# A change to a kernel

A Trainium2 kernel in Tile. Each change is traced through the code before it is run; then its result is given, and at the end why.

## The inputs

From the reference program:

~~~python
D_MODEL = 1024
BATCH = 1
SEQ = 512
DEPTH = 4
GRID_W = 64
CTX_LEN = 256
N_MIXERS = 3
HEAD_DIM = 64
WA_HEADS = D_MODEL // HEAD_DIM
WA_KV_HEADS = WA_HEADS // 4
WA_GROUP = WA_HEADS // WA_KV_HEADS
WINDOW = 128
BLOCK = 128
DA_HEADS = D_MODEL // (2 * HEAD_DIM)
D_FF = 128 * ((8 * D_MODEL // 3 + 127) // 128)
CONV_W = 3
ROPE_BASE = 10000.0
EPS = 1e-6
F32 = jnp.float32
kernel_name = "hybrid_interleaved_dit_trunk"
_drawn_inputs = setup_inputs
def setup_inputs(seed: int = 0) -> dict:
    key = jax.random.key(seed)
    ks = iter(jax.random.split(key, 256))
    def nrm(shape, scale):
        return jax.random.normal(next(ks), shape, F32) * scale
    def gain(n):
        return 1.0 + nrm((n,), 0.02)
    D = D_MODEL
    p = {}
    p["x"] = nrm((BATCH, SEQ, D), 1.0)
    p["c"] = nrm((BATCH, D), 1.0)
    p["ctx"] = nrm((BATCH, CTX_LEN, D), 1.0)
    p["c_ctx"] = nrm((D,), 1.0)
    for i in range(DEPTH):
        kind = i % N_MIXERS
        pre = "l%d_" % i
        p[pre + "ada_w"] = nrm((D, 6 * D), 0.5 * D ** -0.5)
        p[pre + "ada_b"] = nrm((6 * D,), 0.02)
        p[pre + "norm1"] = gain(D)
        p[pre + "norm2"] = gain(D)
        if kind == 0:
            p[pre + "sc_in"] = nrm((D, 3 * D), D ** -0.5)
            p[pre + "sc_conv"] = nrm((CONV_W, D), CONV_W ** -0.5)
            p[pre + "sc_out"] = nrm((D, D), D ** -0.5)
        elif kind == 1:
            p[pre + "wa_qkv"] = nrm((D, (WA_HEADS + 2 * WA_KV_HEADS) * HEAD_DIM), D ** -0.5)
            p[pre + "wa_qnorm"] = gain(HEAD_DIM)
            p[pre + "wa_knorm"] = gain(HEAD_DIM)
            p[pre + "wa_sink"] = nrm((WA_HEADS,), 0.5)
            p[pre + "wa_out"] = nrm((WA_HEADS * HEAD_DIM, D), (WA_HEADS * HEAD_DIM) ** -0.5)
        else:
            p[pre + "da_qkv"] = nrm((D, 3 * D), D ** -0.5)
            p[pre + "da_qnorm"] = gain(HEAD_DIM)
            p[pre + "da_knorm"] = gain(HEAD_DIM)
            p[pre + "da_lq1"] = nrm((HEAD_DIM,), 0.1)
            p[pre + "da_lk1"] = nrm((HEAD_DIM,), 0.1)
            p[pre + "da_lq2"] = nrm((HEAD_DIM,), 0.1)
            p[pre + "da_lk2"] = nrm((HEAD_DIM,), 0.1)
            p[pre + "da_subln"] = gain(2 * HEAD_DIM)
            p[pre + "da_out"] = nrm((D, D), D ** -0.5)
        p[pre + "ffn_up"] = nrm((D, 2 * D_FF), D ** -0.5)
        p[pre + "ffn_conv_w"] = nrm((CONV_W, D_FF), CONV_W ** -0.5)
        p[pre + "ffn_conv_b"] = nrm((D_FF,), 0.02)
        p[pre + "ffn_down"] = nrm((D_FF, D), D_FF ** -0.5)
    return p
def setup_inputs(seed=0):
    import zlib
    import numpy as np
    out = dict(_drawn_inputs(seed))
    spreads = {}
    factors = {'l0_norm1': 3.896,
     'l0_norm2': 8.0,
     'l0_ffn_conv_b': 8.0,
     'l1_ada_b': 2.936,
     'l1_norm1': 8.0,
     'l1_norm2': 8.0,
     'l1_wa_qnorm': 8.0,
     'l1_wa_knorm': 8.0,
     'l1_wa_sink': 8.0,
     'l1_ffn_conv_b': 24.05,
     'l2_norm1': 30.78,
     'l2_norm2': 22.522,
     'l2_da_qnorm': 39.249,
     'l2_da_knorm': 45.543,
     'l2_da_lq1': 16.773,
     'l2_da_lk1': 3.392,
     'l2_da_lq2': 64.0,
     'l2_da_lk2': 5.394,
     'l2_da_subln': 64.0,
     'l2_ffn_conv_b': 32.589,
     'l3_norm1': 5.43,
     'l3_norm2': 64.0,
     'l3_ffn_conv_b': 64.0}
    for name, (base, spread) in spreads.items():
        noise = np.random.default_rng([zlib.crc32(name.encode()), seed]).standard_normal(out[name].shape)
        drawn = base * np.exp(spread * noise) if base else spread * noise
        out[name] = jnp.asarray(drawn.astype(out[name].dtype))
    for name, factor in factors.items():
        out[name] = (out[name] * factor).astype(out[name].dtype)
    return out
~~~

## The kernel

This version passes the check below. Parts that the changes do not touch are left out, as marked.

~~~python
import math
from contextlib import ExitStack
import concourse.bass as bass
import concourse.tile as tile
from concourse import mybir
from concourse.masks import make_identity
F32 = mybir.dt.float32
F32R = mybir.dt.float32r
AF = mybir.ActivationFunctionType
ALU = mybir.AluOpType
AX = mybir.AxisListType
PSUM = bass.MemoryType.PSUM
P = 128
D = 1024
KC = D // P
SEQ = 512
CTX = 256
TOK = SEQ + CTX
D_FF = 2816
NF = D_FF // P
DEPTH = 4
HD = 64
EPS = 1e-6
LAM_INIT = 0.8 - 0.6 * math.exp(-0.3 * 2)
LAT = (0, SEQ, 0)
H0, H1 = (0, SEQ // 2, 0), (0, SEQ // 2, SEQ // 2)
CTXS = (1, CTX, 0)
REGIONS = (CTXS, LAT)
OFF = {0: 0, 1: SEQ}
def parts_of(regions):
    return [q for r in regions for q in ((H0, H1) if r is LAT else (r,))]
GRP = 2
class Trunk:
    def __init__(self, tc, A, out, stop=None):
        self.tc, self.nc, self.A, self.out, self.stop = tc, tc.nc, A, out, stop
        self.xside = "left"
    def plan_weights(self):
        A = self.A
# ... lines 39 to 76 left out
    def _fetch(self):
        i = len(self.wraw)
        raw = self.wpool.tile([P, D], F32, name=f"wr{i}", tag="wr", bufs=self.WR)
        self.nc.sync.dma_start(raw, self.wplan[i])
        self.wraw.append(raw)
    def _split(self):
        i = len(self.wready)
        raw = self.wraw[i]
        hi = self.wpool.tile([P, D], F32R, name=f"wh{i}", tag="wh", bufs=self.WS)
        lo = self.wpool.tile([P, D], F32R, name=f"wl{i}", tag="wl", bufs=self.WS)
        self.nc.scalar.copy(hi, raw)
        self.nc.vector.tensor_tensor(lo, raw, hi.bitcast(F32), ALU.subtract)
        self.wready.append((hi, lo))
        self.wraw[i] = None
    def get_w(self, src):
        i = self.wpos
        while len(self.wraw) < min(len(self.wplan), i + self.LR):
            self._fetch()
        while len(self.wready) < min(len(self.wplan), i + self.LA + 1):
            self._split()
        assert self.wplan[i] is src or repr(self.wplan[i]) == repr(src)
        self.wpos += 1
        r = self.wready[i]
        self.wready[i] = None
        return r
    def ps(self, name):
        return self.pp.tile([P, 1024], F32, name=name, tag="ps", bufs=2)
    def pb(self, name):
        return self.pp.tile([P, 512], F32, name=name, tag="pb", bufs=4)
    def pt(self, name):
        return self.pp.tile([P, 512], F32, name=name, tag="pb", bufs=4)
    def small(self, n, name):
        return self.cp.tile([P, n], F32, name=name, tag=f"sm{n}", bufs=8)
    def ntmp(self, name, dt=F32):
        return self.cp.tile([P, SEQ], dt, name=name, tag="nt", bufs=4)
    def mm3(self, ps, wh, wl, xh, xl, first, last):
        mm = self.nc.tensor.matmul
        mm(ps, wh, xh, start=first, stop=False)
        mm(ps, wh, xl, start=False, stop=False)
        mm(ps, wl, xh, start=False, stop=last)
    def tr(self, out, x):
        self.nc.tensor.transpose(out.bitcast(F32R), x, self.identr)
    def rstd(self, v, src, n, width):
        nc = self.nc
        nc.vector.tensor_scalar(v, src, 1.0 / width, EPS, ALU.mult, ALU.add)
        r = self.small(n, "rstd")
        nc.gpsimd.tensor_tensor(r, v, self.mhalf[:, :n], ALU.pow)
        return r
    def bcast_cols(self, ps, r, n):
        for t in range(n):
            self.nc.tensor.matmul(ps[:, t * P:(t + 1) * P], r[:, t:t + 1].to_broadcast([P, P]), self.ident,
                                  start=True, stop=True)
    def setup(self, es):
        tc, nc, A = self.tc, self.nc, self.A
        self.cp = cp = es.enter_context(tc.tile_pool(name="const", bufs=1))
        self.pp = es.enter_context(tc.tile_pool(name="psum", bufs=1, space=PSUM))
        self.WR, self.WS = 3, 5
        self.wpool = es.enter_context(tc.tile_pool(name="w", bufs=1))
        pk = cp.tile([P, self.A["pack"].shape[1]], F32, name="pack")
        nc.sync.dma_start(pk, self.A["pack"])
        pos = 0
        def take(*dims):
            nonlocal pos
            n = math.prod(dims)
            v = pk[:, pos:pos + n]
            pos += n
            if len(dims) == 2:
                return v.rearrange("p (a b) -> p a b", b=dims[1])
            return v
        craw = take(KC, 2)
        self.cpair = cp.tile([P, KC, 2], F32, name="csilu")
        nc.scalar.activation(self.cpair, craw, AF.Silu)
        self.ident = cp.tile([P, P], F32, name="ident")
        make_identity(nc, self.ident)
        self.identr = cp.tile([P, P], F32R, name="identr")
        nc.vector.tensor_copy(self.identr, self.ident)
        self.ones = cp.tile([P, P], F32, name="ones")
        nc.gpsimd.memset(self.ones, 1.0)
        self.mhalf = cp.tile([P, 8], F32, name="mhalf")
# ... lines 156 to 165 left out
        for l in range(DEPTH):
            for s in ((0, 1) if l < 3 else (0,)):
                self.mods[l, s] = cp.tile([P, 6, KC], F32, name=f"mod{l}_{s}")
        hL = [cp.tile([P, SEQ], F32, name=f"hL{k}") for k in range(KC)]
        self.hC2 = [cp.tile([P, 2, CTX], F32, name=f"hC{k}") for k in range(KC // 2)]
        hC = [self.hC2[k // 2][:, k % 2, :] for k in range(KC)]
        self.h = {0: hL, 1: hC}
    def load_h(self):
        for k in range(KC):
            self.nc.sync.dma_start(self.h[1][k], self.A["ctx"][k])
        for k in range(KC):
            self.nc.sync.dma_start(self.h[0][k], self.A["x"][k])
    def ada_vecs(self, l, m):
        return (0, 1) if l < 2 or (l == 2 and m < 2) else (0,)
    def ada_first(self, m):
        nc = self.nc
        acc = self.ps(f"adaf{m}")
        for k in range(KC):
            raw = self.wpool.tile([P, D], F32, name=f"adaf{m}_{k}", tag="wr", bufs=self.WR)
            nc.sync.dma_start(raw, self.A["l0_ada_w"][k, m])
            for j in (0, 512):
                nc.tensor.matmul(acc[0:2, j:j + 512], self.cpair[:, k, :], raw[:, j:j + 512], start=k == 0, stop=k == KC - 1)
        yield
        row = self.adap.tile([2, D], F32, name=f"adar{m}", tag="acc0", bufs=2)
        nc.vector.tensor_copy(row, acc[0:2, :])
        pst = self.pb(f"adat{m}")[:, :2 * KC]
        for j in range(KC):
            nc.tensor.transpose(pst[:, 2 * j:2 * j + 2], row[:, j * P:(j + 1) * P], self.ident[0:2, 0:2])
        pv = pst.rearrange("p (k v) -> p v k", v=2)
        for v in (0, 1):
            nc.vector.tensor_tensor(self.mods[0, v][:, m, :], pv[:, v, :], self.ada_b[0][:, m, :], ALU.add)
        yield
    def ada_mod(self, l, m):
        nc = self.nc
        vecs = self.ada_vecs(l, m)
        acc = {v: self.adap.tile([P, D], F32, name=f"acc{l}_{m}_{v}", tag=f"acc{v}", bufs=2 - v) for v in vecs}
        for k in range(KC):
            raw = self.wpool.tile([P, D], F32, name=f"adaw{l}_{m}_{k}", tag="wr", bufs=self.WR)
            nc.sync.dma_start(raw, self.A[f"l{l}_ada_w"][k, m])
            for v in vecs:
                c = self.cpair[:, k, v:v + 1]
                if k == 0:
                    nc.scalar.activation(acc[v], raw, AF.Copy, scale=c)
                else:
                    nc.vector.scalar_tensor_tensor(acc[v], raw, c, acc[v], ALU.mult, ALU.add)
            yield
        for v in vecs:
            nc.gpsimd.partition_all_reduce(acc[v], acc[v], P, bass.bass_isa.ReduceOp.add)
            i = (l * 6 + m) * 2 + v
            nc.gpsimd.dma_start(self.arow[i:i + 1, :], acc[v][0:1, :])
            col = self.small(KC, "acol")
            nc.gpsimd.dma_start(col, self.arow[i].rearrange("(k p) -> p k", p=P))
            nc.vector.tensor_tensor(self.mods[l, v][:, m, :], col, self.ada_b[l][:, m, :], ALU.add)
        yield
    def ada_run(self, which):
        for l, m in which:
            yield from self.ada_mod(l, m)
    def tick(self, n):
        for _ in range(n):
            if next(self.ada, "end") == "end":
                break
    def norm_steps(self, l, s, second):
# ... lines 228 to 231 left out
        mod = self.mods[l, sid]
        g = (self.g2 if second else self.g1)[l]
        base = 3 if second else 0
        gsc = self.small(KC, "gsc")
        nc.vector.scalar_tensor_tensor(gsc, mod[:, base + 1, :], 1.0, g, ALU.add, ALU.mult)
        acc = self.ntmp("nacc")[:, :T]
        for k in range(KC):
            if k == 0:
                nc.scalar.activation(acc, h[0], AF.Square)
            else:
                sq = self.ntmp("nsq")[:, :T]
                nc.scalar.activation(sq, h[k], AF.Square)
                nc.gpsimd.tensor_tensor(acc, acc, sq, ALU.add)
            yield
        yield
        yield
        nt = T // P
        pst = self.pt("nps")
        for t in range(nt):
            nc.tensor.matmul(pst[:, t * P:(t + 1) * P], acc[:, t * P:(t + 1) * P], self.ones, start=True, stop=True)
        v = self.small(nt, "nv")
        r = self.rstd(v, pst.rearrange("p (t q) -> p t q", q=P)[:, :nt, 0], nt, D)
        yield
        yield
        rb = pst[:, T:2 * T]
        self.bcast_cols(rb, r, nt)
        yield
        xs = []
        self.xn_next[s] = xs
        for k in range(KC):
            t1 = self.cp.tile([P, T], F32, name="nt1", tag="n1", bufs=3)
            nc.vector.scalar_tensor_tensor(t1, h[k], gsc[:, k:k + 1], rb, ALU.mult, ALU.mult)
            hi = xp.tile([P, T], F32R, name=f"xh{sid}_{off}_{k}", tag=f"xh{sid}", bufs=KC * (2 - sid))
            lo = xp.tile([P, T], F32R, name=f"xl{sid}_{off}_{k}", tag=f"xl{sid}", bufs=KC * (2 - sid))
            sh = mod[:, base, k:k + 1]
            nc.scalar.activation(hi, t1, AF.Identity, bias=sh)
            nc.vector.scalar_tensor_tensor(lo, t1, sh, hi.bitcast(F32), ALU.add, ALU.subtract)
            xs.append((hi, lo))
            if k % 2:
                yield
    def project(self, src, xn, regions, name):
        wh, wl = self.get_w(src)
        ps = self.ps(name)
        for s in parts_of(regions):
            sid, T, off = s
            o = ps[:, OFF[sid] + off:OFF[sid] + off + T]
            for k in range(KC):
                xh, xl = xn[s][k]
                w = slice(k * P, (k + 1) * P)
                self.mm3(o, wh[:, w], wl[:, w], xh, xl, k == 0, k == KC - 1)
        return ps
    def down_steps(self, units, ws, gate, parts, pools):
        nc = self.nc
        n = 0
        for part in parts:
            for oc in range(KC):
                for sid, T, off in part:
                    ps = pools[n % len(pools)]("pd")[:, :T]
                    n += 1
                    for i, u in enumerate(units):
                        xh, xl = [v[:, off:off + T] for v in u[sid]]
                        w = slice(oc * P, (oc + 1) * P)
                        self.mm3(ps, ws[i][0][:, w], ws[i][1][:, w], xh, xl, i == 0, i == len(units) - 1)
                    hk = self.h[sid][oc][:, off:off + T]
                    nc.vector.scalar_tensor_tensor(hk, ps, gate[sid][:, oc:oc + 1], hk, ALU.mult, ALU.add)
                    yield
    def down(self, units, rows, gate, streams, split=False):
        ws = [self.get_w(r) for r in rows]
        if split:
            self.boundary(units, ws, gate, parts_of(streams))
            return
        for _ in self.down_steps(units, ws, gate, [list(streams)], (self.pt, self.pb)):
            pass
    def begin(self, s):
        if self.next is None or s not in parts_of(self.next[1]):
            return iter(())
        if self.xn_next is None:
            self.close_x()
            self.open_x()
            self.xn_next = {}
        return self.norm_steps(self.next[0], s, self.next[2])
    def boundary(self, units, ws, gate, parts, before=()):
        prev = list(before)
        for s in parts:
            nrm = self.begin(s)
            for _ in self.down_steps(units, ws, gate, [[s]], (self.pt, self.pb)):
                next(nrm, None)
                for g in prev:
                    next(g, None)
            for g in prev:
                for _ in g:
                    pass
            prev = [nrm]
        for _ in prev[0]:
            pass
    def fill(self, n):
        while n and self.filler:
            if next(self.filler[0], self) is self:
                self.filler.pop(0)
            else:
                n -= 1
    def pads(self, y, streams):
        self.gp = []
        for i in range(2):
            g = y.tile([P, TOK + 4], F32, name=f"gp{i}")
            for col in (0, SEQ + 1, TOK + 2):
                self.nc.gpsimd.memset(g[:, col:col + 1], 0.0)
            self.gp.append(g)
    def taps(self, y, gp, w, b, n):
        nc = self.nc
        t = y.tile([P, TOK + 2], F32, name="cv", tag="cv", bufs=3)[:, :n]
        if b is None:
            nc.vector.tensor_scalar(t, gp[:, 1:1 + n], w[:, 1:2], 1.0, ALU.mult, ALU.mult)
        else:
            nc.vector.tensor_scalar(t, gp[:, 1:1 + n], w[:, 1:2], b, ALU.mult, ALU.add)
        nc.vector.scalar_tensor_tensor(t, gp[:, 0:n], w[:, 0:1], t, ALU.mult, ALU.add)
        nc.vector.scalar_tensor_tensor(t, gp[:, 2:2 + n], w[:, 2:3], t, ALU.mult, ALU.add)
        return t
    def unit(self, y, t, ps, streams):
        nc = self.nc
        W = sum(T for _, T, _ in streams)
        m = y.tile([P, TOK], F32, name="fm", tag="fm", bufs=2)
        for sid, T, _ in streams:
# ... lines 355 to 357 left out
        hi = y.tile([P, TOK], F32R, name="mh", tag="mh", bufs=2 * GRP)
        lo = y.tile([P, TOK], F32R, name="ml", tag="ml", bufs=2 * GRP)
        nc.scalar.copy(hi[:, :W], m[:, :W])
        nc.vector.tensor_tensor(lo[:, :W], m[:, :W], hi[:, :W].bitcast(F32), ALU.subtract)
        return {sid: (hi[:, OFF[sid]:OFF[sid] + T], lo[:, OFF[sid]:OFF[sid] + T]) for sid, T, _ in streams}
    def span(self, streams):
        return TOK + 1 if len(streams) == 2 else SEQ
    def pairs(self, n, up, rows, gate, streams, ticks):
        prev = None
        for g in range(n // GRP + 1):
            cur = None
            if g < n // GRP:
                fs = list(range(g * GRP, g * GRP + GRP))
                us = []
                for f in fs:
                    us.append(up(f))
                    if f < n - GRP:
                        self.tick(ticks)
                cur = (us, [rows[f] for f in fs])
            if prev is not None:
                self.down(*prev, gate, streams, split=(g == n // GRP))
            prev = cur
    def ffn(self, l, xn, streams, y, ticks=0):
        nc, A = self.nc, self.A
        n = self.span(streams)
        def up(f):
            gp = self.gp[f % 2]
            pg = self.project(A[f"l{l}_ffn_up"][NF + f], xn, streams, "pg")
            for sid, T, _ in streams:
                o = OFF[sid]
                nc.scalar.copy(gp[:, o + sid + 1:o + sid + 1 + T], pg[:, o:o + T])
            t = self.taps(y, gp, self.fcw[l][:, f, :], self.fcb[l][:, f:f + 1], n)
            nc.scalar.activation(t, t, AF.Silu)
            pa = self.project(A[f"l{l}_ffn_up"][f], xn, streams, "pa")
            return self.unit(y, t, pa, streams)
        gate = {sid: self.mods[l, sid][:, 5, :] for sid, _, _ in streams}
        self.pairs(NF, up, A[f"l{l}_ffn_down"], gate, streams, ticks)
    def conv_mixer(self, l, xn, streams, y, ticks=0):
        nc, A = self.nc, self.A
        n = self.span(streams)
        W = sum(T for _, T, _ in streams)
        win = A[f"l{l}_sc_in"]
        def up(c):
            gp = self.gp[c % 2]
            pc = self.project(win[KC + c], xn, streams, "pc")
            cs = y.tile([P, TOK], F32, name="cs", tag="fm", bufs=2)
            nc.scalar.copy(cs[:, :W], pc[:, :W])
            ph = self.project(win[2 * KC + c], xn, streams, "ph")
            for sid, T, _ in streams:
                o = OFF[sid]
                nc.vector.tensor_tensor(gp[:, o + sid + 1:o + sid + 1 + T], cs[:, o:o + T], ph[:, o:o + T], ALU.mult)
            t = self.taps(y, gp, self.scw[l][:, c, :], None, n)
            pb = self.project(win[c], xn, streams, "pb")
            return self.unit(y, t, pb, streams)
        gate = {sid: self.mods[l, sid][:, 2, :] for sid, _, _ in streams}
        self.pairs(KC, up, A[f"l{l}_sc_out"], gate, streams, ticks)
    def rope_tables(self, l, kind, yt):
        nc, A = self.nc, self.A
        cosf = yt.tile([P, SEQ // P, HD], F32, name=f"cos{l}", tag="pt", bufs=self.PT)
        nc.sync.dma_start(cosf, A["cos"])
        sinf = yt.tile([P, SEQ // P, HD], F32, name=f"sin{l}", tag="pt", bufs=self.PT)
        nc.sync.dma_start(sinf, A["sin"])
        gains = yt.tile([P, 2, 2, HD], F32, name=f"gain{l}")
        nc.sync.dma_start(gains, A[f"l{l}_gain"])
        tabs = {}
        for which, sc in (("q", HD ** -0.5), ("k", 1.0)):
# ... lines 424 to 426 left out
            gc = yt.tile([P, SEQ // P, HD], F32, name=f"gc{l}{which}")
            gs = yt.tile([P, SEQ // P, HD], F32, name=f"gs{l}{which}")
# ... lines 429 to 433 left out
    def qk_post(self, ps, n, tab, tt, out, y):
        nc = self.nc
        gain, gc, gs = tab
        sq = y.tile([P, 512], F32, name="pq", tag="pt", bufs=self.PT)[:, :n * HD]
# ... lines 438 to 441 left out
        t0 = y.tile([P, 512], F32, name="pt0", tag="pt", bufs=self.PT)[:, :n * HD]
# ... lines 443 to 445 left out
        o3 = out.rearrange("p (h d) -> p h d", d=HD)
        if tt is None:
            nc.vector.tensor_tensor(o3, t0.rearrange("p (h d) -> p h d", d=HD), gain[:, None, :].to_broadcast(sh3), ALU.mult)
            return
        u = y.tile([P, 512], F32, name="pu", tag="pt", bufs=self.PT)[:, :n * HD]
        nc.vector.tensor_tensor(u.rearrange("p (h d) -> p h d", d=HD), t0.rearrange("p (h d) -> p h d", d=HD),
                                gc[:, tt, None, :].to_broadcast(sh3), ALU.mult)
        w = y.tile([P, 512], F32, name="pw", tag="pt", bufs=self.PT)[:, :n * HD]
# ... lines 454 to 460 left out
    def tok_x(self, xn, tt):
        s, o = ((H0, H1, CTXS)[tt // 2], tt % 2 * P)
        return [(xh[:, o:o + P], xl[:, o:o + P]) for xh, xl in xn[s]]
    def tok_project(self, srcs, xn, tts, post):
        ws = [self.get_w(s) for s in srcs]
        for i, tt in enumerate(tts):
# ... lines 467 to 477 left out
    def window_gqa(self, xn):
        nc, A = self.nc, self.A
        yc = self.tc.tile_pool(name="y1", bufs=1, side=self.yside)
        y = yc.__enter__()
        NT = TOK // P
        self.PT = 3
        ytc = self.tc.tile_pool(name="yt1", bufs=1, side=self.yside)
# ... lines 485 to 487 left out
        nsink = y.tile([P, 16], F32, name="nsink")
        nc.vector.tensor_scalar(nsink, sink, -1.0, None, ALU.mult)
        identr = self.identr
        kT1 = {0: y.tile([P, 4, SEQ], F32R, name="kT1L"), 1: y.tile([P, 4, CTX], F32R, name="kT1C")}
        kT2 = {0: y.tile([P, 2, SEQ], F32R, name="kT2L"), 1: y.tile([P, 2, CTX], F32R, name="kT2C")}
        vh = [y.tile([P, 256], F32R, name=f"vh{t}") for t in range(NT)]
        vl = [y.tile([P, 256], F32R, name=f"vl{t}") for t in range(NT)]
        qraw = [y.tile([P, D], F32, name=f"qraw{t}") for t in range(NT)]
        def rope_tt(tt):
            return tt if tt < SEQ // P else None
        def post_kv(tt, ps):
            nc.scalar.copy(vh[tt], ps[:, 256:512])
            nc.vector.tensor_tensor(vl[tt], ps[:, 256:512], vh[tt].bitcast(F32), ALU.subtract)
            kr = yt.tile([P, 512], F32, name="kr", tag="pt", bufs=self.PT)[:, :256]
            self.qk_post(ps[:, 0:256], 4, tabs["k"], rope_tt(tt), kr, yt)
            ks = yt.tile([P, 4, 2, HD], F32R, name="ks", tag="pt", bufs=self.PT)
            kl = yt.tile([P, 512], F32R, name="kl", tag="pt", bufs=self.PT)[:, :256]
# ... lines 505 to 518 left out
            def post_q(tt, ps, grp=grp):
                self.qk_post(ps, 8, tabs["q"], rope_tt(tt), qraw[tt][:, grp * 512:(grp + 1) * 512], yt)
# ... lines 521 to 523 left out
        mc = self.tc.tile_pool(name="mid", bufs=1, side=self.xside)
        mp = mc.__enter__()
        xb = self.open_x()
        maskf = xb.tile([P, 384], F32, name="maskf", tag="P", bufs=8)
# ... lines 528 to 532 left out
        mask = xb.tile([P, 384], F32R, name="mask")
        nc.vector.tensor_copy(mask, maskf)
        def pre(j, tt):
            half = j % 2
            qs = xb.tile([P, 4, 2, HD], F32R, name="qs", tag="qs", bufs=1)
            q3 = qraw[tt][:, j * 256:(j + 1) * 256].rearrange("p (h d) -> p h d", d=HD)
            nc.scalar.copy(qs[:, :, half, :], q3)
            nc.vector.tensor_tensor(qs[:, :, 1 - half, :], q3, qs[:, :, half, :].bitcast(F32), ALU.subtract)
            pt = self.pb("pqt")
            for i in range(4):
                self.tr(pt[:, i * P:(i + 1) * P], qs[:, i].rearrange("p a d -> p (a d)"))
            qT = xb.tile([P, 4, P], F32R, name="qT", tag="qT", bufs=2)
            nc.scalar.copy(qT, pt.rearrange("p (i t) -> p i t", i=4))
            return qT
        def keys_of(tt):
            if tt >= SEQ // P:
                return [4, 5], 0, 0
            b0, b1 = max(0, tt - 1), min(SEQ // P - 1, tt + 1)
            return list(range(b0, b1 + 1)) + [4, 5], b0, (b1 - b0 + 1) * P
        def scores(j, tt, qT, plist):
            hs = slice((j % 2) * HD, (j % 2) * HD + HD)
            keys, b0, nl = keys_of(tt)
            nk = nl + CTX
            lo0 = 512 - nl
            nm = self.small(4, "nm")
            sums = self.small(4, "sums")
            for i in range(4):
                s = self.ps("psS")
                if nl:
                    o = s[:, lo0:512]
                    m0 = (b0 - (tt - 1)) * P
                    nc.tensor.matmul(o, identr, mask[:, m0:m0 + nl], start=True, stop=False)
                    nc.tensor.matmul(o, qT[:, i, :], kT1[0][:, j, b0 * P:b0 * P + nl], start=False, stop=False)
                    nc.tensor.matmul(o, qT[hs, i, :], kT2[0][hs, j // 2, b0 * P:b0 * P + nl], start=False, stop=True)
                o = s[:, 512:768]
                nc.tensor.matmul(o, qT[:, i, :], kT1[1][:, j, :], start=True, stop=False)
                nc.tensor.matmul(o, qT[hs, i, :], kT2[1][hs, j // 2, :], start=False, stop=True)
                sv = s[:, lo0:lo0 + nk]
                hd = 4 * j + i
                nc.vector.tensor_reduce(nm[:, i:i + 1], sv, axis=AX.X, op=ALU.max, negate=True)
                nc.vector.tensor_tensor(nm[:, i:i + 1], nm[:, i:i + 1], nsink[:, hd:hd + 1], ALU.min)
                p = xb.tile([P, 640], F32, name="pP", tag="P", bufs=8)[:, :nk]
                nc.scalar.activation(p, sv, AF.Exp, bias=nm[:, i:i + 1], accum_out=sums[:, i:i + 1])
                plist.append(p)
                yield
            es = self.small(4, "es")
            nc.vector.tensor_tensor(es, nm, sink[:, 4 * j:4 * j + 4], ALU.add)
            nc.scalar.activation(es, es, AF.Exp)
            nc.vector.tensor_tensor(sums, sums, es, ALU.add)
            rs = self.small(4, "rs")
            nc.vector.reciprocal(rs, sums)
            for i in range(4):
                nc.gpsimd.tensor_scalar(plist[i], plist[i], rs[:, i:i + 1], 1.0, ALU.mult, ALU.mult)
        def values(j, tt, plist, mid):
            half = j % 2
            hs = slice(half * HD, half * HD + HD)
            keys, b0, nl = keys_of(tt)
            po = self.pb("pO")
            vs = slice((j // 2) * P, (j // 2) * P + P)
            for n, kt in enumerate(keys):
                pT = self.pt("pPT")
                for i in range(4):
                    nc.tensor.transpose(pT[:, i * P:(i + 1) * P], plist[i][:, n * P:(n + 1) * P], self.ident)
                th, tl = self.ntmp("pTh", F32R), self.ntmp("pTl", F32R)
                nc.scalar.copy(th, pT)
                nc.vector.tensor_tensor(tl, pT, th.bitcast(F32), ALU.subtract)
                self.mm3(po, vh[kt][:, vs], vl[kt][:, vs], th, tl, n == 0, n == len(keys) - 1)
                yield
            mh, ml = mid
            o = tt * P if nl else tt * P - SEQ
            pv = po[hs].rearrange("p (c t) -> p c t", c=4)
            nc.scalar.copy(mh[hs, :, o:o + P], pv)
            nc.vector.tensor_tensor(ml[hs, :, o:o + P], pv, mh[hs, :, o:o + P].bitcast(F32), ALU.subtract)
        gate = {sid: self.mods[1, sid][:, 2, :] for sid, _, _ in REGIONS}
        units = []
        for pr in range(2):
            for s, ts in ((CTXS, (4, 5)), (LAT, (0, 1, 2, 3))):
                units += [(pr, s, tt, 2 * pr + e, tt == ts[0] and e == 0, tt == ts[-1] and e == 1) for tt in ts for e in (0, 1)]
        mids, ws, qTs, pls = {}, {}, {}, {}
        for u in range(2):
            qTs[u] = pre(units[u][3], units[u][2])
        def start(u):
            pls[u] = []
            return scores(units[u][3], units[u][2], qTs.pop(u), pls[u])
        for _ in start(0):
            pass
        for u, (pr, s, tt, j, first, last) in enumerate(units):
            if first:
                mids[pr, s] = [mp.tile([P, 4, s[1]], F32R, name=f"m{x}{s[0]}", tag=f"m{x}{s[0]}", bufs=1 + s[0]) for x in "hl"]
            run = [values(j, tt, pls.pop(u), mids[pr, s])]
            if u + 1 < len(units):
                run.insert(0, start(u + 1))
            n = 0
            while run:
                run = [g for g in run if next(g, self) is not self]
                n += 1
                if n == 2 and u + 2 < len(units):
                    qTs[u + 2] = pre(units[u + 2][3], units[u + 2][2])
                self.fill(1)
            if last:
                if s is CTXS:
                    ws[pr] = [self.get_w(A["l1_wa_out"][pr * 4 + c]) for c in range(4)]
                mh, ml = mids[pr, s]
                us = [{s[0]: (mh[:, c, :], ml[:, c, :])} for c in range(4)]
                if u + 1 < len(units):
                    self.filler.append(self.down_steps(us, ws[pr], gate, [[s]], (self.pb,)))
        self.fill(1000)
        self.close_x()
        yc.__exit__(None, None, None)
        self.xside = self.yside
        nrm = self.begin(CTXS)
        for _ in range(KC):
            next(nrm, None)
        self.boundary(us, ws[1], gate, (H0, H1), [nrm])
        mc.__exit__(None, None, None)
    def diff_attn(self, xn):
        nc, A = self.nc, self.A
        yc = self.tc.tile_pool(name="y2", bufs=1, side=self.yside)
        y = yc.__enter__()
        NT = TOK // P
        self.PT = 4
        ytc = self.tc.tile_pool(name="yt2", bufs=1, side=self.yside)
        dr = self.tc.tile_pool(name="vsp", bufs=1, space=bass.MemoryType.DRAM)
        vsp = dr.__enter__().tile([8, P, NT, P], F32, name="vspill")
        nlam = y.tile([P, 1], F32, name="nlam")
        kraw = [y.tile([P, D], F32, name=f"kraw{t}") for t in range(NT)]
        qraw = {}
        for t in range(4):
            qraw[0, t] = self.hC2[t].rearrange("p a t -> p (a t)")
            qraw[1, t] = y.tile([P, 512], F32, name=f"qraw1_{t}")
        yt = ytc.__enter__()
        tabs = self.rope_tables(2, "da", yt)
        lq = yt.tile([P, 4, HD], F32, name="lq", tag="pt", bufs=self.PT)
        nc.sync.dma_start(lq, A["l2_lam"])
        lp = yt.tile([P, 2, HD], F32, name="lp", tag="pt", bufs=self.PT)
# ... lines 668 to 670 left out
        nc.scalar.activation(ls, ls, AF.Exp)
        nc.vector.scalar_tensor_tensor(nlam, ls[:, 1:2], LAM_INIT, ls[:, 0:1], ALU.subtract, ALU.subtract)
        subg = self.subln
        nc.vector.tensor_scalar(subg, subg, 1.0 - LAM_INIT, None, ALU.mult)
        tts = list(range(NT))
        for grp in range(2):
            def post_v(tt, ps, grp=grp):
                vt = yt.tile([P, 4, P], F32, name="vt", tag="pt", bufs=self.PT)
                nc.scalar.copy(vt, ps.rearrange("p (h e) -> p h e", h=4))
                nc.sync.dma_start(vsp[grp * 4:grp * 4 + 4, :, tt, :].rearrange("h p e -> p h e"), vt)
            self.tok_project([A["l2_da_qkv"][4 + grp, kp] for kp in range(4)], xn, tts, post_v)
        for grp in range(2):
            def post_k(tt, ps, grp=grp):
                self.qk_post(ps, 8, tabs["k"], tt if tt < 4 else None, kraw[tt][:, grp * 512:(grp + 1) * 512], yt)
            self.tok_project([A["l2_da_qkv"][2 + grp, kp] for kp in range(4)], xn, tts, post_k)
        for grp in range(2):
            def post_q(tt, ps, grp=grp):
                self.qk_post(ps, 8, tabs["q"], tt, qraw[grp, tt], yt)
            self.tok_project([A["l2_da_qkv"][grp, kp] for kp in range(4)], xn, tts[:4], post_q)
        ytc.__exit__(None, None, None)
        self.close_x()
        mc = self.tc.tile_pool(name="mid", bufs=1, side=self.xside)
        mp = mc.__enter__()
        xb = self.open_x()
        def prep(hd, st):
            cs = slice(hd * P, (hd + 1) * P)
            vr = xb.tile([P, NT, P], F32, name="vr", tag="vr", bufs=1)
            nc.sync.dma_start(vr, vsp[hd])
            vh = xb.tile([P, NT, P], F32R, name="vh", tag="vhl", bufs=4)
            vl = xb.tile([P, NT, P], F32R, name="vl", tag="vhl", bufs=4)
            nc.scalar.copy(vh, vr)
            nc.gpsimd.tensor_tensor(vl, vr, vh.bitcast(F32), ALU.subtract)
            kT1 = [xb.tile([P, TOK], F32R, name=f"kT1_{c}", tag="kT1", bufs=4) for c in range(2)]
            kT2 = xb.tile([P, TOK], F32R, name="kT2", tag="kT2", bufs=2)
            st.update(vh=vh, vl=vl, kT1=kT1, kT2=kT2)
            yield
            for t0 in (0, 2, 4):
                ks = xb.tile([P, 2, 2, 2, HD], F32R, name="ks", tag="ks", bufs=2)
                kl = xb.tile([P, 2, P], F32R, name="kl", tag="kl", bufs=2)
                for a in range(2):
                    k3 = kraw[t0 + a][:, cs].rearrange("p (c d) -> p c d", c=2)
                    nc.scalar.copy(ks[:, a], k3[:, :, None, :].to_broadcast([P, 2, 2, HD]))
                    nc.vector.tensor_tensor(kl[:, a].rearrange("p (c d) -> p c d", c=2), k3, ks[:, a, :, 0, :].bitcast(F32), ALU.subtract)
                yield
                pt = self.pb("pkt")
                for a in range(2):
                    for c in range(2):
                        self.tr(pt[:, c * 256 + a * P:c * 256 + (a + 1) * P],
                                            ks[:, a, c].rearrange("p e d -> p (e d)"))
                for c in range(2):
                    nc.scalar.copy(kT1[c][:, t0 * P:(t0 + 2) * P], pt[:, c * 256:(c + 1) * 256])
                yield
                pt = self.pb("pkt2")
                for a in range(2):
                    self.tr(pt[:, a * P:(a + 1) * P], kl[:, a])
                nc.scalar.copy(kT2[:, t0 * P:(t0 + 2) * P], pt[:, :256])
                yield
        def qprep(hd, tt):
            st = xb.tile([P, 4, HD], F32R, name="qst", tag="qst", bufs=2)
            qc = (hd % 4) * P
            q3 = qraw[hd // 4, tt][:, qc:qc + P].rearrange("p (c d) -> p c d", c=2)
            nc.scalar.copy(st[:, 0:4:3, :], q3)
            nc.vector.tensor_tensor(st[:, 1:3, :], q3, st[:, 0:4:3, :].bitcast(F32), ALU.subtract)
            pt = self.pb("pqt")
            for c in range(2):
                self.tr(pt[:, c * P:(c + 1) * P], st[:, 2 * c:2 * c + 2].rearrange("p a d -> p (a d)"))
            qT = xb.tile([P, 2, P], F32R, name="qT", tag="qT", bufs=3)
            nc.scalar.copy(qT, pt[:, :256].rearrange("p (c t) -> p c t", c=2))
            return qT
        def scores(hd, qp, st, avs):
            kT1, kT2, s0 = st["kT1"], st["kT2"], st["s0"]
            for tt in (2 * qp, 2 * qp + 1):
                qT = qprep(hd, tt)
                yield
                s1 = self.small(1, "s1")
                sums = [s0[:, tt:tt + 1], s1]
                pts = []
                for c in range(2):
                    s = self.ps("psS")
                    hs = slice(c * HD, c * HD + HD)
                    for a, b in ((0, 512), (512, 768)):
                        nc.tensor.matmul(s[:, a:b], qT[:, c, :], kT1[c][:, a:b], start=True, stop=False)
                        nc.tensor.matmul(s[:, a:b], qT[hs, c, :], kT2[hs, a:b], start=False, stop=True)
                    nm = self.small(1, "nm")
                    nc.vector.tensor_reduce(nm, s[:, :TOK], axis=AX.X, op=ALU.max, negate=True)
                    p = xb.tile([P, TOK], F32, name="pP", tag="P", bufs=6)
                    nc.scalar.activation(p, s[:, :TOK], AF.Exp, bias=nm, accum_out=sums[c])
                    pts.append(p)
                    yield
                rs = self.small(1, "rs")
                nc.vector.reciprocal(rs, s1)
                nc.vector.scalar_tensor_tensor(rs, rs, nlam, s0[:, tt:tt + 1], ALU.mult, ALU.mult)
                nc.vector.scalar_tensor_tensor(pts[0], pts[1], rs, pts[0], ALU.mult, ALU.add)
                avs.append(pts[0])
        def values(qp, st, avs):
            vh, vl, oraw = st["vh"], st["vl"], st["oraw"]
            po = self.pb("pO")[:, :256]
            for n in range(0, NT, 2):
                pT = self.pt("pPT")
                for b in range(2):
                    for i in range(2):
                        nc.tensor.transpose(pT[:, b * 256 + i * P:b * 256 + (i + 1) * P],
                                            avs[i][:, (n + b) * P:(n + b + 1) * P], self.ident)
                th = xb.tile([P, 2, 256], F32R, name="aTh", tag="aT", bufs=4)
                tl = xb.tile([P, 2, 256], F32R, name="aTl", tag="aT", bufs=4)
                pv = pT.rearrange("p (b t) -> p b t", b=2)
                nc.scalar.copy(th, pv)
                nc.vector.tensor_tensor(tl, pv, th.bitcast(F32), ALU.subtract)
                for b in range(2):
                    t = n + b
                    self.mm3(po, vh[:, t, :], vl[:, t, :], th[:, b, :], tl[:, b, :], t == 0, t == NT - 1)
                yield
            nc.scalar.copy(oraw[:, qp * 256:(qp + 1) * 256], po)
        def finish(st, us):
            oraw, s0 = st["oraw"], st["s0"]
            sq = self.ntmp("osq")
            nc.scalar.activation(sq, oraw, AF.Square)
            yield
            pss = self.pb("oss")
            for t in range(4):
                nc.tensor.matmul(pss[:, t * P:(t + 1) * P], sq[:, t * P:(t + 1) * P], self.ones, start=True, stop=True)
            e = self.small(4, "oe")
            nc.vector.scalar_tensor_tensor(e, s0, EPS, s0, ALU.mult, ALU.mult)
            v = self.small(4, "ov")
            nc.vector.scalar_tensor_tensor(v, pss.rearrange("p (t q) -> p t q", q=P)[:, :, 0], 1.0 / P, e, ALU.mult, ALU.add)
            r = self.small(4, "rstd")
            nc.gpsimd.tensor_tensor(r, v, self.mhalf[:, :4], ALU.pow)
            yield
            yield
            pst = self.pb("ops")
            self.bcast_cols(pst, r, 4)
            on = self.ntmp("on")
            nc.vector.scalar_tensor_tensor(on, oraw, subg, pst, ALU.mult, ALU.mult)
            mh = mp.tile([P, SEQ], F32R, name="mh", tag="mh", bufs=3)
            ml = mp.tile([P, SEQ], F32R, name="ml", tag="ml", bufs=3)
            nc.scalar.copy(mh, on)
            nc.vector.tensor_tensor(ml, on, mh.bitcast(F32), ALU.subtract)
            us.append({0: (mh, ml)})
            yield
        gate = {0: self.mods[2, 0][:, 2, :]}
        states = [dict() for _ in range(8)]
        for _ in prep(0, states[0]):
            pass
        avs = {}
        def out_proj(us, hd):
            ws = [self.get_w(A["l2_da_out"][hd - 1 + i]) for i in range(2)]
            if hd < 7:
                yield from self.down_steps(us, ws, gate, [[LAT]], (self.pb,))
            else:
                self.last = (us, ws)
        def start(v):
            hd, qp = divmod(v, 2)
            st = states[hd]
            if qp == 0:
                st["s0"] = self.small(4, "s0")
                st["oraw"] = self.ntmp("oraw")
            avs[v] = []
            return scores(hd, qp, st, avs[v])
        us = []
        prepper = None
        for _ in start(0):
            pass
        for v in range(16):
            hd, qp = divmod(v, 2)
            run = [values(qp, states[hd], avs.pop(v))]
            if qp == 0 and hd < 7:
                prepper = prep(hd + 1, states[hd + 1])
            if qp == 1 and prepper is not None:
                for _ in prepper:
                    pass
                prepper = None
            if v + 1 < 16:
                run.insert(0, start(v + 1))
            while run:
                run = [g for g in run if next(g, self) is not self]
                if prepper is not None:
                    next(prepper, None)
                    next(prepper, None)
                self.fill(2)
            if qp == 1:
                self.filler.append(finish(states[hd], us))
                if hd % 2:
                    self.filler.append(out_proj(us, hd))
                    us = []
        self.fill(1000)
        dr.__exit__(None, None, None)
        self.close_x()
        yc.__exit__(None, None, None)
        self.xside = self.yside
        self.boundary(*self.last, gate, (H0, H1))
        mc.__exit__(None, None, None)
    def run(self):
# ... lines 863 to 865 left out
        dp = es.enter_context(tc.tile_pool(name="arow", bufs=1, space=bass.MemoryType.DRAM))
        self.arow = dp.tile([12 * DEPTH, D], F32, name="adarows")
        self.plan_weights()
        adac = tc.tile_pool(name="ada", bufs=1, side=self.yside)
        self.adap = adac.__enter__()
        f1, f0 = self.ada_first(1), self.ada_first(0)
        next(f1)
        self.load_h()
        next(f0)
        next(f1)
        next(f0)
        self.ada = self.ada_run([(0, m) for m in (2, 4, 3)])
        phases = [(0, REGIONS, False), (0, REGIONS, True), (1, REGIONS, False), (1, REGIONS, True),
# ... lines 879 to 881 left out
        self.xn_next = None
        self.next = phases[0]
        for s in parts_of(REGIONS):
            for _ in self.begin(s):
                pass
        for i, (l, streams, second) in enumerate(phases):
            xn, self.xn_next = self.xn_next, None
            self.next = phases[i + 1] if i + 1 < len(phases) else None
            if l % 3 == 0 and not second:
                yc = tc.tile_pool(name=f"y{i}", bufs=1, side=self.yside)
                y = yc.__enter__()
                self.pads(y, streams)
                self.conv_mixer(l, xn, streams, y, ticks=5)
            elif not second:
                (self.window_gqa if l == 1 else self.diff_attn)(xn)
            else:
                if l % 3:
                    yc = tc.tile_pool(name=f"y{i}", bufs=1, side=self.yside)
# ... lines 900 to 903 left out
                if l in (1, 2):
                    adac = tc.tile_pool(name=f"ada{l}", bufs=1, side=self.yside)
                    self.adap = adac.__enter__()
                    self.ada = self.ada_run([(l + 1, m) for m in (1, 0, 2, 4, 3, 5)])
                self.ffn(l, xn, streams, y, ticks=4 if l == 0 else 3)
                self.tick(1000)
                if l == 0:
# ... lines 911 to 914 left out
                if l == 0:
                    adac.__exit__(None, None, None)
            if self.done(f"{'ffn' if second else 'mix'}{l}"):
                if l % 3 == 0 and not second:
                    yc.__exit__(None, None, None)
                    if l == 0:
# ... lines 921 to 929 left out
    def open_x(self):
        self.xc = self.tc.tile_pool(name="x", bufs=1, side=self.xside)
        self.xp = self.xc.__enter__()
        return self.xp
    def close_x(self):
        if self.xc is not None:
            self.xc.__exit__(None, None, None)
            self.xc = None
    @property
    def yside(self):
        return "right" if self.xside == "left" else "left"
    def done(self, name):
        return self.stop == name
def _layout(i):
# ... lines 944 to 946 left out
    C = np.ascontiguousarray
    def chan(v):
        return C(v.reshape(-1, P).T)
    a["x"] = C(f["x"][0].T.reshape(KC, P, SEQ))
    a["ctx"] = C(f["ctx"][0].T.reshape(KC, P, CTX))
    for l in range(DEPTH):
        p = f"l{l}_"
        a[p + "ada_w"] = C(f[p + "ada_w"].reshape(KC, P, 6, D).transpose(0, 2, 1, 3))
        def cols(w):
            return C(w.reshape(KC, P, -1, P).transpose(2, 1, 0, 3).reshape(-1, P, D))
        def rows(w):
            return C(w.reshape(-1, P, D))
        def groups(w):
            return C(w.reshape(KC // 2, 2, P, -1, 512).transpose(3, 0, 2, 1, 4).reshape(-1, KC // 2, P, D))
        a[p + "ffn_up"] = cols(f[p + "ffn_up"])
        a[p + "ffn_down"] = rows(f[p + "ffn_down"])
        if l % 3 == 0:
            a[p + "sc_in"] = cols(f[p + "sc_in"])
            a[p + "sc_out"] = rows(f[p + "sc_out"])
            continue
        kind = "wa" if l == 1 else "da"
        a[f"{p}{kind}_qkv"] = groups(f[f"{p}{kind}_qkv"])
        wo = f[f"{p}{kind}_out"]
# ... lines 970 to 972 left out
    def taps(w):
        return w.reshape(3, -1, P).transpose(2, 1, 0)
    def rep(v):
        return np.broadcast_to(v, (P,) + v.shape)
    def gain(g):
        return rep(np.stack([g, g.reshape(2, 2, HD // 4)[:, ::-1].reshape(HD)]))
    L = range(DEPTH)
# ... lines 980 to 999 left out
def kernel(**inputs):
# ... lines 1001 to 1005 left out
    A = {k: nc.dram_tensor(k, v.shape, mybir.dt.from_np(v.dtype), kind="ExternalInput").ap() for k, v in arrays.items()}
    out = nc.dram_tensor("out", (KC, P, SEQ), F32, kind="ExternalOutput").ap()
# ... lines 1008 to 1013 left out
~~~

## The check

Each version is built for the chip and then run in the instruction-level simulator with its race detector on. The run must end, and the outputs must be finite and agree with the reference within bounds. A version can fail by a data race, a semaphore race, a deadlock, NaN or inf, wrong values, a read of memory that it has not written, or a refusal by the build. The simulator fills memory that was never written with NaN and refuses most reads of bytes that still belong to an earlier tile. Tile gives a tile its slot at its first write; tiles of one tag take their slots in the order in which the code first writes them, while other ready work may be reordered; a deadlock over slots is found when the kernel is built.

## Change 1, to the kernel above

~~~diff
--- before.py
+++ after.py
@@ -324,6 +324,13 @@
             prev = [nrm]
         for _ in prev[0]:
             pass
+    def weave(self, run, slots, every):
+        for i in range(slots):
+            for g, n in run:
+                for _ in range((i + 1) * n // slots - i * n // slots):
+                    next(g, None)
+            if (i + 1) % every == 0:
+                self.fill(1)
     def fill(self, n):
         while n and self.filler:
             if next(self.filler[0], self) is self:
@@ -739,9 +746,11 @@
             return qT
         def scores(hd, qp, st, avs):
             kT1, kT2, s0 = st["kT1"], st["kT2"], st["s0"]
-            for tt in (2 * qp, 2 * qp + 1):
-                qT = qprep(hd, tt)
-                yield
+            qTs = {0: qprep(hd, 2 * qp)}
+            yield
+            for n in range(2):
+                tt = 2 * qp + n
+                qT = qTs.pop(n)
                 s1 = self.small(1, "s1")
                 sums = [s0[:, tt:tt + 1], s1]
                 pts = []
@@ -757,6 +766,9 @@
                     nc.scalar.activation(p, s[:, :TOK], AF.Exp, bias=nm, accum_out=sums[c])
                     pts.append(p)
                     yield
+                    if n == 0 and c == 0:
+                        qTs[1] = qprep(hd, tt + 1)
+                        yield
                 rs = self.small(1, "rs")
                 nc.vector.reciprocal(rs, s1)
                 nc.vector.scalar_tensor_tensor(rs, rs, nlam, s0[:, tt:tt + 1], ALU.mult, ALU.mult)
@@ -765,21 +777,27 @@
         def values(qp, st, avs):
             vh, vl, oraw = st["vh"], st["vl"], st["oraw"]
             po = self.pb("pO")[:, :256]
-            for n in range(0, NT, 2):
-                pT = self.pt("pPT")
-                for b in range(2):
-                    for i in range(2):
-                        nc.tensor.transpose(pT[:, b * 256 + i * P:b * 256 + (i + 1) * P],
-                                            avs[i][:, (n + b) * P:(n + b + 1) * P], self.ident)
-                th = xb.tile([P, 2, 256], F32R, name="aTh", tag="aT", bufs=4)
-                tl = xb.tile([P, 2, 256], F32R, name="aTl", tag="aT", bufs=4)
-                pv = pT.rearrange("p (b t) -> p b t", b=2)
-                nc.scalar.copy(th, pv)
-                nc.vector.tensor_tensor(tl, pv, th.bitcast(F32), ALU.subtract)
-                for b in range(2):
-                    t = n + b
-                    self.mm3(po, vh[:, t, :], vl[:, t, :], th[:, b, :], tl[:, b, :], t == 0, t == NT - 1)
-                yield
+            ts = []
+            for n in range(0, NT + 2, 2):
+                if n < NT:
+                    pT = self.pt("pPT")
+                    for b in range(2):
+                        for i in range(2):
+                            nc.tensor.transpose(pT[:, b * 256 + i * P:b * 256 + (i + 1) * P],
+                                                avs[i][:, (n + b) * P:(n + b + 1) * P], self.ident)
+                    th = xb.tile([P, 2, 256], F32R, name="aTh", tag="aT", bufs=4)
+                    tl = xb.tile([P, 2, 256], F32R, name="aTl", tag="aT", bufs=4)
+                    pv = pT.rearrange("p (b t) -> p b t", b=2)
+                    nc.scalar.copy(th, pv)
+                    nc.vector.tensor_tensor(tl, pv, th.bitcast(F32), ALU.subtract)
+                    ts.append((th, tl))
+                    yield
+                if n:
+                    th, tl = ts.pop(0)
+                    for b in range(2):
+                        t = n - 2 + b
+                        self.mm3(po, vh[:, t, :], vl[:, t, :], th[:, b, :], tl[:, b, :], t == 0, t == NT - 1)
+                    yield
             nc.scalar.copy(oraw[:, qp * 256:(qp + 1) * 256], po)
         def finish(st, us):
             oraw, s0 = st["oraw"], st["s0"]
@@ -832,21 +850,18 @@
             pass
         for v in range(16):
             hd, qp = divmod(v, 2)
-            run = [values(qp, states[hd], avs.pop(v))]
+            run = [(values(qp, states[hd], avs.pop(v)), 7)]
             if qp == 0 and hd < 7:
                 prepper = prep(hd + 1, states[hd + 1])
+            if v + 1 < 16:
+                run.insert(0, (start(v + 1), 7))
+            if prepper is not None:
+                run.append((prepper, 6))
+            self.weave(run, 12, 2)
             if qp == 1 and prepper is not None:
                 for _ in prepper:
                     pass
                 prepper = None
-            if v + 1 < 16:
-                run.insert(0, start(v + 1))
-            while run:
-                run = [g for g in run if next(g, self) is not self]
-                if prepper is not None:
-                    next(prepper, None)
-                    next(prepper, None)
-                self.fill(2)
             if qp == 1:
                 self.filler.append(finish(states[hd], us))
                 if hd % 2:
~~~

### Trace

1. The diff, hunk by hunk.
   - `weave(run, slots, every)` is new. It advances each generator n times spread over `slots` slots, with a `fill(1)` after every `every` slots.
   - `scores`: the second `qprep` moves to after the first score matrix. Tags touched are `qst` (2), `qT` (3), `pb` (4), `P` (6) and `ps` (2).
   - `values`: the `mm3` of a key pair is delayed by one transposed pair. Tags touched are `aT` (4) and `pb`; the accumulator is `po`.
   - The main loop over v: `while run` becomes `self.weave(run, 12, 2)`, the prepper joins `run` with 6 steps, and the block that drains the prepper at `qp == 1` now stands after the weave. It touches `kT1` (4), `kT2` (2), `vhl` (4) and `ks`/`kl` (2 each).

2. `weave` arithmetic. Over i = 0..11 the differences `(i + 1) * n // slots - i * n // slots` telescope to n. For n = 7, steps fall at i = 1, 3, 5, 6, 8, 10, 11. For n = 6, they fall at i = 1, 3, 5, 7, 9, 11. Within a slot the order is that of the list: scores (`run.insert(0, ...)`), then values, then prepper (`run.append`).

3. Is 7 enough for `scores`? The yields are: after the first `qprep` (1), n=0 c=0 (2), second `qprep` (3), n=0 c=1 (4), n=1 c=0 (5), n=1 c=1 (6). The seventh call runs the closing `rs` lines and appends the second `pts[0]`. `avs[v]` then holds two tiles when `avs.pop(v)` is used next. Seven is exact.

4. Is 7 enough for `values`? With NT = 6, n takes 0, 2, 4, 6.
   - n=0 yields once.
   - n=2 yields after the transposes and after the `mm3` for t = 0, 1.
   - n=4 does the same for t = 2, 3.
   - n=6 skips the transposes, since 6 < 6 is false, does t = 4, 5 and yields.

   That is six yields, and the seventh call runs `nc.scalar.copy(oraw[...], po)`. The flags `t == 0` and `t == NT - 1` still open and close one group.

5. Slots of `aT`. At n=2 the second pair is written while the first is pending in `ts`, so four tiles are live, which matches `bufs=4`. At n=4 the new pair reuses the slots of pair 0, whose `mm3` is already emitted at the n=2 trip. There is no cyclic wait there.

6. Slots of `qT`, `qst` and `P`. `qTs[1]` is made while `qTs[0]` is still needed for c=1: two `qT` against three. In `P`, two averaged tiles of v remain and the four of v+1 come, so six against `bufs=6`. Each `pts[1]` has its last read emitted before the next tt's tiles are written. That fits.

7. PSUM `pb`. `po` stays for a whole `values` run. `pPT`, `pqt`, `pkt` and `pkt2` are each read out in the step that writes them, and a filler holds at most one or two in turn (`oss`, `ops`, `pd`). Writes follow code order and each holder's releasing read is emitted near its writes, so no cycle appears over four buffers.

8. Now the prepper, by steps. `prep` has one yield after `vh`, `vl`, then three per `t0`:
   - call 1: `vh`, `vl`
   - call 2: ks for t0=0
   - call 3: `kT1` columns 0:256
   - call 4: `kT2` columns 0:256
   - call 5: ks for t0=2
   - call 6: `kT1` columns 256:512
   - call 7: `kT2` columns 256:512
   - call 8: ks for t0=4
   - call 9: `kT1` columns 512:768
   - call 10: `kT2` columns 512:768
   - call 11: end

   Six calls per v, over v = 2hd and 2hd+1, give 12, so it does end by v = 2hd+1.

9. Does it end before its reader? At v=0 (hd=0, qp=0) `prepper = prep(1, states[1])` is created, and the weave gives it calls 1 to 6. `start(1)` there is head 0, qp 1, whose keys were prepared wholly by `for _ in prep(0, states[0])`. Nothing is wrong at v=0.

10. At v=1 (hd=0, qp=1), `start(2)` has `divmod(2, 2)` = (1, 0), so it takes `states[1]`, the head being prepared. In the old order the drain `for _ in prepper: pass` stood before `run.insert(0, start(v + 1))`; now it follows `self.weave(run, 12, 2)`. By slot:
   - Slot 1: scores call 1 does `qprep`; prepper call 7 writes `kT2` 256:512.
   - Slot 3: scores call 2 emits `nc.tensor.matmul(s[:, a:b], qT[:, c, :], kT1[c][:, a:b], ...)` for (0, 512) and (512, 768), and the `kT2[hs, a:b]` matmuls. Prepper call 8 comes after it.
   - Slot 5: prepper call 9, the first write of `kT1` columns 512:768.
   - Slot 7: prepper call 10, the first write of `kT2` columns 512:768.

   The slot-3 matmuls thus read `kT1[0][:, 512:768]` and `kT2[0:64, 512:768]` before the code has issued any write of those columns in these tiles.

11. Can scheduling rescue the read? The dependency is traced in code order: a read followed by a write is a write-after-read, so the later copy `nc.scalar.copy(kT1[c][:, t0 * P:(t0 + 2) * P], ...)` for t0=4 waits for the matmul. Reordering cannot put it first.

12. What do the bytes hold? `kT1` has four buffers and head 0 took two; head 1's two tiles are the third and fourth of the tag, so no earlier `kT1` tile filled them. `kT2` has two and head 1 takes the second. The tiles own their slots, through the writes of columns 0:256, but columns 512:768 were not written as part of them. They hold either the never-written filling or leftovers of an earlier pool at those addresses. Either way it is an unwritten read, met at v=1 and repeated for each next head at odd v up to 13.

13. Correction of scope for step 10: scores call 4 (slot 6, c=1) reads `kT1[1]` 512:768 after call 9 and is fine there, but its `kT2[64:128, 512:768]` read is still before call 10 at slot 7. Calls 5 and 6 (slots 8 and 10) come after everything is written. So only the first token tile (tt = 0) of each head from 1 to 7 is hit.

14. Remaining places. `self.fill(1)` runs six times per v. A head pair spans four v, or 24 fills, against about 4 + 4 yields of `finish` and 8 of `down_steps`, so the filler keeps up with `mh` `bufs=3`. `oraw` of head hd+1 is first written at the end of a `values` run, after which four `nt` buffers still cover `osq` and `on`.

15. Weighing. Counts, `aT`, `P` and PSUM all hold. The moved drain is certain on every schedule: head 1's scores read the context-key columns of `kT1[0]` and `kT2` before any write. The forecast is a refusal for reading memory not written by its tile; NaN in the scores, or finite wrong values from leftovers, are the weaker alternatives should the read be let through.

Verdict before the run: it reads memory that it has not written, or goes out of bounds (chance of passing: 3 in 100).

### Result

The version read memory that it had not written, or went out of bounds.

~~~text
RuntimeError: Attempt to read data for sbuf tensor kT1_0_21101 (id: 2368) accessed memory that's potentially conflicting with
  - acc2_0_1_14526 (line 201, 
~~~

## Trying a fix

Step 10 found it: `kT1_0` is `kT1[0]`, whose columns 512:768 the slot-3 matmul reads unwritten. `acc2_0_1`, from `ada_mod` at line 201, supplies step 12's leftovers; the message is cut there. `prep` must finish at even v: its eleven calls fit that weave.

~~~diff
--- before.py
+++ after.py
@@ -857,5 +857,5 @@
                 run.insert(0, (start(v + 1), 7))
             if prepper is not None:
-                run.append((prepper, 6))
+                run.append((prepper, 11))
             self.weave(run, 12, 2)
             if qp == 1 and prepper is not None:
~~~

Ten yields need eleven calls, so the whole of `prep` is issued at even v, before `start` of the next head; the later drain finds nothing left. `vhl` and `kT1` slots reused there belong to head hd - 1, whose reads are already issued. More `pb` tiles pass beside `po`, each emptied in its own step. A slot deadlock or a second fault hidden behind the refusal remains possible but unlikely. Chance of passing: 88 in 100.

The patched version passed the check.

The pass confirms that the columns are written before the next head's scores read them; the version was not run on a chip. The patch cures the fault: ten writing steps and the call that ends `prep` fit the even v. What it gives up is change 1's overlap of key preparation with odd v, where the weave and the drain now receive an exhausted generator. No second fault appeared. Slot 3 was never tested alone.

## Why change 1 failed

The deciding rule is in the stated check: most reads of bytes that still belong to an earlier tile are refused, and this matmul's read is one of them. A tile's slot is its own from the first write, but that write makes only its own columns readable. Before the change the drain stood ahead of `start(v + 1)`, so every write of a head's keys preceded its first score matmul in code order, and each matmul then waited for the copies. The old loop also called `prep` twice in each of its seven rounds at even v, so its eleven calls ended there and the drain found nothing left. Change 1 both cut the calls at even v to six and moved the drain behind the weave, and the fault needs both: with either one alone, the writes still precede `start(v + 1)` of the next head.

A chip would be harmed: the code puts the matmul before the copies, so scores over the context keys would use stale bytes (not run).

The trace in hindsight. The forecast was right. Step 10 decided it, and the counts of steps 2 and 8 on which it rests hold. The result settles step 12's open choice for the named tile: the bytes were leftovers of an earlier tile, not never-written filling. That the named tile is head 1's is likely, since the message does not say so. The further reads in `kT2` and at later odd v were not shown separately by a run. The pass of the patched version bears out that the trace's counts of slots and buffers left no second fault, with all of `prep` now at even v.

To carry over. When a change spreads a producer generator over a loop or moves the line that exhausts it, count its calls slot by slot against the first consumer call that reads each column range, including the trip in which the consumer of the next item starts.
